# A change to a kernel

A Trainium2 kernel in raw Bass. Each change is traced through the code before it is run; then its result is given, and at the end why.

## The inputs

From the reference program:

~~~python
D_MODEL = 1024
BATCH = 1
SEQ = 256
DEPTH = 2
HEAD_DIM = 64
ROT_DIM = HEAD_DIM // 4
ROPE_THETA = 500000.0
NORM_EPS = 1e-6
NEG_INF = -1e30
MOBA_HEADS = 8
MOBA_BLOCK = 256
MOBA_TOPK = 3
MOBA_Q_CHUNK = 32
NSA_HEADS = 8
NSA_KV_HEADS = 2
NSA_GROUP = NSA_HEADS // NSA_KV_HEADS
NSA_CMP_LEN = 32
NSA_CMP_STRIDE = 16
NSA_CMP_HIDDEN = 256
NSA_SEL_BLOCK = 64
NSA_SEL_TOPK = 16
NSA_WINDOW = 512
NSA_Q_CHUNK = 32
NSA_FORCE = 1e4
DIFF_HEADS = 8
DIFF_QK_DIM = HEAD_DIM
DIFF_V_DIM = 2 * HEAD_DIM
DIFF_Q_CHUNK = 128
FFN_HIDDEN = -(-8 * D_MODEL // (3 * 256)) * 256
MOBA_W = MOBA_HEADS * HEAD_DIM
NSA_Q_W = NSA_HEADS * HEAD_DIM
NSA_KV_W = 3 * 2 * NSA_KV_HEADS * HEAD_DIM
NSA_GATE_W = 3 * NSA_HEADS
SPARSE_IN = 3 * MOBA_W + NSA_Q_W + NSA_KV_W + NSA_GATE_W
SPARSE_SPLITS = [MOBA_W, 2 * MOBA_W, 3 * MOBA_W, 3 * MOBA_W + NSA_Q_W, 3 * MOBA_W + NSA_Q_W + NSA_KV_W]
SPARSE_OUT = MOBA_W + NSA_Q_W
DIFF_OUT = DIFF_HEADS * DIFF_V_DIM
DEPTH_2 = 1
GRID_W = 64
EPS = 1e-6
def setup_inputs(seed=0):
    out = dict(first_inputs(seed))
    for name, value in second_inputs(seed + 1).items():
        if name != "x":
            out[name + "_2"] = value
    return out
def setup_inputs(seed=0):
    import zlib
    import numpy as np
    out = dict(_drawn_inputs(seed))
    spreads = {}
    factors = {'attn_norm': 3.66,
     'moba_q_norm': 8.0,
     'moba_k_norm': 8.0,
     'nsa_q_norm': 8.0,
     'nsa_k_norm': 8.0,
     'nsa_cmp_pos': 6.029,
     'diff_q_norm': 7.973,
     'diff_k_norm': 8.0,
     'diff_out_norm': 4.986,
     'ctx_2': 2.796,
     'c_ctx_2': 4.506,
     'ada_b_2': 3.192,
     'norm_g_2': 5.607,
     'dn_norm_g_2': 8.0,
     'final_g_2': 2.799}
    for name, (base, spread) in spreads.items():
        noise = np.random.default_rng([zlib.crc32(name.encode()), seed]).standard_normal(out[name].shape)
        drawn = base * np.exp(spread * noise) if base else spread * noise
        out[name] = jnp.asarray(drawn.astype(out[name].dtype))
    for name, factor in factors.items():
        out[name] = (out[name] * factor).astype(out[name].dtype)
    return out
~~~

## The kernel

This version passes the check below. Parts that the changes do not touch are left out, as marked.

~~~python
import math
from contextlib import ExitStack
import concourse.bass as bass
import numpy as np
from concourse import mybir
ALU = mybir.AluOpType
ACT = mybir.ActivationFunctionType
AX = mybir.AxisListType
F32 = mybir.dt.float32
F32R = mybir.dt.float32r
I32 = mybir.dt.int32
U32 = mybir.dt.uint32
P = 128
D = 1024
KT = D // P
S = 256
TT = S // P
EPS = 1e-6
NEG = -1e30
CW = 512
WIDE = CW // 2
AW = 2 * D
# ... lines 23 to 35 left out
DN_HEADS = 8
DN_CONV = 5
ROW = 64
NKEYS = 128
TOPK = 16
PHEADS = 8
EARLY = 64
SC = 384
class Stage:
    def __init__(self, nc, name):
        self.nc, self.name, self.stack, self.sems = nc, name, ExitStack(), []
# ... lines 47 to 50 left out
        for sem in self.sems:
# ... lines 52 to 55 left out
    def sb(self, name, shape, dtype=F32):
        return self.stack.enter_context(self.nc.sbuf_tensor(f"{self.name}_{name}", shape, dtype))
    def ps(self, name, shape):
        return self.stack.enter_context(self.nc.psum_tensor(f"{self.name}_{name}", shape, F32))
    def sem(self, name):
        self.sems.append(self.nc.alloc_semaphore(f"{self.name}_{name}"))
        return self.sems[-1]
# ... lines 63 to 67 left out
class InOrder:
    def __init__(self, engine, done):
        self.engine, self.done, self.n = engine, done, 0
# ... lines 71 to 74 left out
class Counted:
    def __init__(self, engine, done):
        self.engine, self.done, self.n = engine, done, 0
# ... lines 78 to 81 left out
    def wait(self, n):
        if n:
            self.engine.wait_ge(self.done, n)
def row_chunk(weights, chunk):
    n, c = divmod(chunk, KT)
# ... lines 87 to 98 stand in the diff
            for _, row, columns in self.vectors:
                if n * AW < columns:
                    yield row[:, n * AW:(n + 1) * AW], self.bias[n * AW:(n + 1) * AW]
    def zero(self, pool):
        for part, _ in self.parts():
            pool.memset(part, 0.0).then_inc(self.zeroed, 1)
    def load_bias(self, sp):
        for n, (part, bias) in enumerate(self.parts()):
            sp.wait_ge(self.zeroed, n + 1)
# ... lines 108 to 121 stand in the diff
            dve.wait_ge(self.bias_loaded, 16 * len(list(self.parts())))
        for silu_c, row, columns in self.vectors:
            if n * AW >= columns:
                continue
            acc = row[:, n * AW:(n + 1) * AW]
            last = dve.scalar_tensor_tensor(acc, w, silu_c[:, c:c + 1], acc, ALU.mult, ALU.add)
        last.then_inc(self.folded, 1)
class Sums:
    def __init__(self, nc, k, st, row, jobs, banks):
        self.k, self.row, self.jobs, self.banks = k, row, jobs, banks
        self.psum = st.ps("sum_psum", [P, banks, CW])
        self.summed, self.moved = (st.sem(n) for n in ("summed", "sum_moved"))
    def sum(self, pe):
        for n, j in enumerate(self.jobs):
            if n >= self.banks:
                pe.wait_ge(self.moved, n - self.banks + 1)
            pe.matmul(self.psum[:, n % self.banks, :], self.k["ones"][:], self.row[:, j * CW:(j + 1) * CW], start=True,
                      stop=True).then_inc(self.summed, 1)
    def move(self, act):
        for n, j in enumerate(self.jobs):
            act.wait_ge(self.summed, n + 1)
            act.copy(self.row[:, j * CW:(j + 1) * CW], self.psum[:, n % self.banks, :]).then_inc(self.moved, 1)
class Feed:
    def __init__(self, st, name, sources, slots):
        self.sources, self.slots, self.ring = sources, slots, len(slots)
        self.loaded = [st.sem(f"{name}_loaded{i}") for i in range(self.ring)]
    def slot(self, j):
        return self.slots[j % self.ring]
    def load(self, sp, j):
        to = self.slot(j)[:, 0:self.sources[j].shape[-1]]
        sp.dma_start(to, self.sources[j]).then_inc(self.loaded[j % self.ring], 16)
# ... lines 153 to 155 left out
    def wait(self, engine, j):
        engine.wait_ge(self.loaded[j % self.ring], 16 * (j // self.ring + 1))
def ring_slots(st, name, columns, ring=3):
    w = st.sb(name, [P, ring, columns])
    return [w[:, i, :] for i in range(ring)]
PIECES = 4
# ... lines 162 to 164 left out
        "incl": pst.sb("incl", [P, 2, P]),
# ... lines 166 to 171 left out
        "silu_c": pst.sb("silu_c", [P, 3, KT]),
# ... lines 173 to 182 left out
        ring = 4
# ... lines 184 to 187 left out
        vectors = st.ps("vectors", [P, 4, CW])
        psum = st.ps("psum", [P, 4, CW])
        slot_loaded = [st.sem(f"slot_loaded{i}") for i in range(ring)]
        pos_loaded, x_loaded, c_loaded, gains_loaded, b_loaded, filled, freq_set, reduced, tables, dve_done = (
            st.sem(n) for n in ("pos_loaded", "x_loaded", "c_loaded", "gains_loaded", "b_loaded", "filled",
                                "freq_set", "reduced", "tables", "dve_done"))
        c_ready, product, summed, squared, mean_ready, root_ready, h_ready, turned, hi_ready, copied = (
            st.sem(n) for n in ("c_ready", "product", "summed", "squared", "mean_ready", "root_ready", "h_ready",
                                "turned", "hi_ready", "copied"))
        source, bias = weights
        x = k["x"]
        silu_c = k["silu_c"][:, 0, :]
        groups = [(t, half) for t in range(TT) for half in range(2)]
        scale_first = (2, 3, 0, 1)
        block = st.block()
# ... lines 203 to 330 left out
                dve.tensor_tensor(target(k["h_lo"], n), turned_tile(n), target(k["h_hi"], n).bitcast(F32),
                                  ALU.subtract).then_inc(copied, 1)
# ... lines 333 to 357 left out
                act.copy(target(k["h_hi"], n), turned_tile(n)).then_inc(hi_ready, 1)
def normed(nc, k, name, x, g, shift, scale, out_t=None, row=None, loads=(), feeds=()):
# ... lines 360 to 364 left out
        squared, mean_ready, root_ready, h_ready, turned, copied, dve_done, hi_ready, extra = (
            st.sem(n) for n in ("squared", "mean_ready", "root_ready", "h_ready", "turned", "copied", "dve_done",
                                "hi_ready", "extra"))
        sums = Sums(nc, k, st, row[0], [row[1] + n for n in (2, 3, 0, 1)], 4) if row else None
        block = st.block()
# ... lines 370 to 376 left out
        def _(sp):
            for to, of in loads:
                sp.dma_start(to, of).then_inc(extra, 16)
            for feed in feeds:
                feed.begin(sp)
            if loads:
                sp.wait_ge(extra, 16 * len(loads))
# ... lines 384 to 391 left out
                act.copy(target(k["h_hi"] if out_t is None else out_t, n), turned_tile(n)).then_inc(hi_ready, 1)
# ... lines 393 to 407 left out
                dve.tensor_tensor(target(k["h_lo"], n), turned_tile(n), target(k["h_hi"], n).bitcast(F32),
                                  ALU.subtract).then_inc(copied, 1)
# ... lines 410 to 450 left out
def turn(nc, k, name, z, blocks, out_t, transfers=()):
    with Stage(nc, name) as st:
        banks = 6
        psum = st.ps("psum", [P, banks, CW])
        turned, copied = st.sem("turned"), st.sem("copied")
        moved = st.sem("moved")
        pairs = [blocks[i:i + 2] for i in range(0, len(blocks), 2)]
        block = st.block()
        @block.sync
        def _(sp):
            for to, of, arrived in transfers:
                sp.dma_start(to, of).then_inc(arrived, 16)
# ... lines 463 to 480 left out
        def _(dve):
            for n in range(0, len(pairs), 2):
                dve.wait_ge(turned, n + 1)
                dve.tensor_copy(*source(n)).then_inc(copied, 1)
        @block.scalar
        def _(act):
            for n in range(1, len(pairs), 2):
                act.wait_ge(turned, n + 1)
                act.copy(*source(n)).then_inc(moved, 1)
def project(nc, k, name, h_t, chunks, feed, residual=None, out=None, ada=None, row=None, loads=()):
    with Stage(nc, name) as st:
        beside = Modulation(nc, k, st, *ada) if ada else None
        sums = Sums(nc, k, st, row[0], row[1], 2) if row else None
        extra = st.sem("extra")
        halves = list(range(ada[2], ada[3])) if ada else []
        ring = feed.ring
        h_hi, h_lo = k["h_hi"], k["h_lo"]
        w_hi, w_lo = (st.sb(n, [P, 2, KT * WIDE], F32R) for n in ("w_hi", "w_lo"))
        tmp = st.sb("tmp", [P, 2, WIDE])
        psum = st.ps("psum", [P, 4, CW])
        h_hi_ready, h_split, w_hi_ready, w_split, product, taken, scaled, moved = (st.sem(n) for n in (
            "h_hi_ready", "h_split", "w_hi_ready", "w_split", "product", "taken", "scaled", "moved"))
        jobs = [(j, t) for j in range(len(chunks)) for t in range(TT)]
        block = st.block()
# ... lines 505 to 510 left out
        def low_w(engine, j):
            for p, cols in enumerate(parts(j)):
                engine.wait_ge(w_hi_ready, p + 1 if j == 0 else PIECES + j)
                engine.tensor_tensor(w_lo[:, j % 2, cols], feed.slot(j)[:, cols], w_hi[:, j % 2, cols].bitcast(F32),
                                     ALU.subtract).then_inc(w_split, 1)
                if j == 0 and h_t is not None:
                    low_h(engine, p)
# ... lines 518 to 538 left out
            def _(pool):
                beside.zero(pool)
# ... lines 541 to 610 left out
        beside = Modulation(nc, k, st, *ada)
        folds = list(range(ada[2], ada[3]))
        ring = feed.ring
        known = []
        for _, _, _, gain in groups:
            if not any(gain is g for g in known):
                known.append(gain)
        heads = [n // span for _, span, n, _ in groups for _ in range(span)]
        ends, at = {}, -1
        for group in groups:
# ... lines 621 to 624 left out
        h_hi, h_lo = k["h_hi"], k["h_lo"]
        w_hi, w_lo = (st.sb(n, [P, 2, KT * WIDE], F32R) for n in ("w_hi", "w_lo"))
        sq = st.sb("sq", [P, TT, most * HEAD])
# ... lines 628 to 630 left out
        banks = 8
        psum = st.ps("psum", [P, banks, CW])
        w_hi_ready, w_split, product, taken, moved, placed = (st.sem(n) for n in (
            "w_hi_ready", "w_split", "product", "taken", "moved", "placed"))
        gains_loaded, squared, summed, mean_ready, root_ready, factor_ready, rotated = (st.sem(n) for n in (
            "gains_loaded", "squared", "summed", "mean_ready", "root_ready", "factor_ready", "rotated"))
        jobs = [(j, t) for j in range(len(chunks)) for t in range(TT)]
        block = st.block()
# ... lines 639 to 661 left out
        def _(pool):
            beside.zero(pool)
# ... lines 664 to 683 left out
            def low_w(j):
                for p, cols in enumerate(parts(j)):
                    dve.wait_ge(w_hi_ready, p + 1 if j == 0 else PIECES + j)
                    dve.tensor_tensor(w_lo[:, j % 2, cols], feed.slot(j)[:, cols], w_hi[:, j % 2, cols].bitcast(F32),
                                      ALU.subtract).then_inc(w_split, 1)
# ... lines 689 to 743 left out
            def high_w(j):
                feed.wait(act, j)
                if j >= 2:
                    act.wait_ge(product, TT * (j - 1))
                for cols in parts(j):
                    act.copy(w_hi[:, j % 2, cols], feed.slot(j)[:, cols]).then_inc(w_hi_ready, 1)
# ... lines 750 to 791 left out
        beside = Modulation(nc, k, st, *ada)
# ... lines 793 to 812 left out
        block = st.block()
# ... lines 814 to 823 left out
        def _(pool):
            beside.zero(pool)
# ... lines 826 to 882 left out
            def fold(first, last):
                for n in range(first, last):
                    beside.fold(dve, halves[n])
# ... lines 886 to 931 left out
    pairs = []
# ... lines 933 to 939 left out
        ring = 3
# ... lines 941 to 944 left out
        ps = st.ps("ps", [P, 2, 2, CW])
        pp = st.ps("pp", [P, 2, CW])
        po = st.ps("po", [P, 2, CW])
        scored, masked, neg_max, exped, probs, turned, pt_ready, attended, stored, dve_done = (
            st.sem(n) for n in ("scored", "masked", "neg_max", "exped", "probs", "turned", "pt_ready",
                                "attended", "stored", "dve_done"))
        block = st.block()
        parts = ((0, P), (P, SC))
# ... lines 953 to 955 left out
        def _(sp):
            for feed in feeds:
                feed.begin(sp)
# ... lines 959 to 1067 left out
    ring = 3
# ... lines 1069 to 1073 left out
        py = st.ps("py", [P, TT * 2, CW])
# ... lines 1075 to 1077 left out
        gate, spare = feed_v.slot(n_tiles - 3), feed_v.slot(n_tiles - 2)
        tmp = spare.rearrange("p (a n) -> p a n", a=2)
        block = st.block()
# ... lines 1081 to 1164 left out
def chunked(source, width, first=0):
    return [(source[j], first + j * WIDE, WIDE) for j in range(width // WIDE)]
def fed(st, chunks, slots=None):
    return Feed(st, "in", [source for source, _, _ in chunks], slots or ring_slots(st, "w", KT * WIDE))
# ... lines 1169 to 1179 left out
                h_t = sb.sb("h_t", [P, KT, S])
# ... lines 1181 to 1222 left out
def feed_forward(nc, k, ins, layer, m, g, ada, row=None, loads=(), gate_row=None):
    with Stage(nc, f"ffnw{layer}") as sf:
        columns, rows = ins[f"ffn_columns{layer}"], ins[f"ffn_rows{layer}"]
        feeds = (Feed(sf, "u", [columns[i] for i in range(FFN_CHUNKS)], ring_slots(sf, "u", 2 * D)),
                 Feed(sf, "v", [rows[i] for i in range(FFN_CHUNKS)], ring_slots(sf, "v", D)))
# ... lines 1228 to 1273 left out
        def _(pool):
            beside.zero(pool)
# ... lines 1276 to 1397 left out
            def _(pe):
                made.sum(pe)
# ... lines 1400 to 1402 left out
        def _(sp):
            sp.dma_start(g[:], gain.partition_broadcast(P)).then_inc(loaded, 16)
            for feed in feeds:
                feed.begin(sp)
        @block.scalar
        def _(act):
            if gate is not None:
                act.activation(gate, gate, ACT.Silu).then_inc(gated, 1)
            act.wait_ge(mean_ready, 1)
            act.activation(ss[:], ss[:], ACT.Sqrt).then_inc(root_ready, 1)
            if made:
                made.move(act)
# ... lines 1415 to 1555 left out
            def low_w(h):
                pool.wait_ge(w_hi_ready, h + 1)
                pool.tensor_tensor(w_lo[:, h % 2, :], w[:, h % ring, :], w_hi[:, h % 2, :].bitcast(F32), ALU.subtract
                                   ).then_inc(w_split, 1)
# ... lines 1560 to 1663 left out
            def high_w(h):
                act.wait_ge(w_loaded[h % ring], 16 * (h // ring + 1))
                if h >= 2:
                    act.wait_ge(multiplied, h - 1)
                act.copy(w_hi[:, h % 2, :], w[:, h % ring, :]).then_inc(w_hi_ready, 1)
# ... lines 1669 to 1703 left out
def delta_qkv(nc, k, ins, h_t, q_t, k_t, v_t, y, feed):
    with Stage(nc, "dnqkv") as st:
# ... lines 1706 to 1716 left out
        def _(sp):
            sp.dma_start(taps[:], ins["dn_conv"]).then_inc(taps_loaded, 16)
            for b in range(ring, blocks):
                sp.wait_ge(w_split, b - ring + 1)
                feed.load(sp, b)
        @block.gpsimd
        def _(pool):
            for b in range(blocks):
                pool.wait_ge(w_hi_ready, b + 1)
                pool.tensor_tensor(w_lo[:, b % 2, :], feed.slot(b), w_hi[:, b % 2, :].bitcast(F32), ALU.subtract
                                   ).then_inc(w_split, 1)
# ... lines 1728 to 1744 left out
        def _(dve):
# ... lines 1746 to 1752 left out
            for b in range(blocks):
# ... lines 1754 to 1758 left out
                for tap in (0, 1, 3, 4):
                    s = tap - mid
                    for lo, hi, row in ((0, S, ROW), (S, XC, S)):
# ... lines 1762 to 1764 left out
                        of = psum[:, b % 4, lo:hi].rearrange("p (r w) -> p r w", w=row)[
# ... lines 1766 to 1771 left out
        def _(act):
            def high_w(b):
                feed.wait(act, b)
                if b >= 2:
                    act.wait_ge(product, b - 1)
                act.copy(w_hi[:, b % 2, :], feed.slot(b)).then_inc(w_hi_ready, 1)
            high_w(0)
            for c in range(KT):
                act.copy(h_hi[:, c, :], h_t[:, c, :]).then_inc(h_hi_ready, 1)
            high_w(1)
            for b in range(blocks):
                kind, h = b // KT, b % KT
                n = S if b < KT else XC
                to = q_t[:, h, :] if kind == 0 else (k_t, v_t)[kind - 1][h // 4][:, h % 4, 0:n]
                if b + 2 < blocks:
# ... lines 1787 to 1806 stand in the diff
        len_q = st.sb("len_q", [P, TT, DH])
# ... lines 1808 to 1844 stand in the diff
                for h in range(DN_HEADS):
                    at = t * DN_HEADS + h
# ... lines 1847 to 1885 stand in the diff
            act.wait_ge(go_ready, 3)
            act.copy(parts[:, 0:TT, 2, 0, :], to_go[:, 0:TT, 2, :]).then_inc(hi_ready, 1)
            act.activation(k_scale[:], to_go[:, :, 1, :], ACT.Exp).then_inc(exps, 1)
            act.activation(q_scale[:], to_go[:, 0:TT, 2, :], ACT.Exp).then_inc(exps, 1)
# ... lines 1890 to 1907 stand in the diff
                of = e[:, :, lo:lo + DH]
                step(dve.tensor_scalar(of, v, -1.0, None, ALU.mult))
# ... lines 1910 to 1922 stand in the diff
                                     ALU.mult).then_inc(g_ready, 1)
            dve.wait_ge(norm_logged, 2)
            step(dve.tensor_tensor(low_b[:], low_b[:], e[:, :, 0:DH], ALU.subtract))
            for d in range(2):
                heads = slice(d * DN_HEADS, (d + 1) * DN_HEADS)
# ... lines 1928 to 1951 stand in the diff
    BANKS, RING = 4, 3
    with Stage(nc, "dnmat") as st:
        dt = st.sb("dt", [P, RING, 2, 2, P])
        pick = st.sb("pick", [P, DH])
        sel = st.sb("sel", [P, DH, P], F32R)
# ... lines 1957 to 1962 stand in the diff
        sel_made, sel_ready, mask_ready, grams, summed, decays, used = (
            st.sem(n) for n in ("sel_made", "sel_ready", "mask_ready", "grams", "summed", "decays", "used"))
        rows = dg["rows"]
# ... lines 1966 to 1971 stand in the diff
                pair, h0 = units[u]
                if u >= 2:
                    pe.wait_ge(used, done_by[u - 2])
                for n in range(2):
                    for m, t in enumerate((2 * pair, 2 * pair + 1)):
# ... lines 1977 to 1987 left out
            for j, (u, d, kind) in enumerate(jobs):
# ... lines 1989 to 1994 left out
                bank = pexp[:, j % BANKS, :]
# ... lines 1996 to 2006 left out
        def _(dve):
            dve.tensor_tensor(pick[:], k["ident"][:, 0:DH], k["ident"][:, DH:2 * DH], ALU.add).then_inc(sel_made, 1)
            dve.wait_ge(sel_made, 1)
            dve.tensor_copy(sel[:], pick[:].unsqueeze(2).broadcast_to([P, DH, P])).then_inc(sel_ready, 1)
            for j, (u, d, kind) in enumerate(jobs):
                pair, h0 = units[u]
                grid = (pgram if kind else pkq)[:, u % 2, :].rearrange("p (h t s) -> p h t s", h=2, t=2)
                to = (at_m if kind else qd)[:, 2 * pair:2 * pair + 2, d, h0:h0 + 2, :].rearrange("p t h s -> p h t s")
# ... lines 2015 to 2020 stand in the diff
            act.copy(masks[:, 0], k["decay_mask"][:]).then_inc(mask_ready, 1)
            act.copy(masks[:, 1], k["strict"][:]).then_inc(mask_ready, 1)
            act.wait_ge(sel_made, 1)
            act.activation(minus[:], pick[:].unsqueeze(2).broadcast_to([P, DH, P]), ACT.Copy, scale=-1.0
# ... lines 2025 to 2183 left out
def delta_recurrence(nc, k, dg, q_t, k_t, k_tok, v_tok, inv_t, qd, o):
# ... lines 2185 to 2188 left out
    with Stage(nc, "dnrec") as st:
# ... lines 2190 to 2323 left out
        def _(dve):
            done = Counted(dve, dve_done)
            def right_side(i):
# ... lines 2327 to 2330 left out
                scaled = done.at(dve.tensor_tensor(r, four(pks[:, i % 2, :]), factor("k_scale", i), ALU.mult))
# ... lines 2332 to 2334 left out
            def finish(i):
# ... lines 2336 to 2345 left out
                if t < TT:
# ... lines 2347 to 2349 left out
                    to, inner = four(o[:, t, cols]), four(poi[:, n % 2, :])
                    if any(job[0] == t and job[2] == g for job in jobs[:i]):
                        dve.wait_ge(out_done, n)
                        part = done.at(dve.tensor_tensor(to, to, inner, ALU.add))
                        done.wait(part)
                        inner = to
                    dve.tensor_tensor(to, inner, tmp[:, n % 2], ALU.add).then_inc(out_done, 1)
            for i in range(n_jobs + 2):
                if FIRST <= i < n_jobs:
# ... lines 2359 to 2365 stand in the diff
        turned, copied, moved = st.sem("turned"), st.sem("copied"), st.sem("moved")
        jobs = [(v_t, out, t, g) for v_t, out in pairs for t in range(TILES) for g in range(2)]
# ... lines 2368 to 2373 stand in the diff
        def _(pe):
            for n, (v_t, _, t, g) in enumerate(jobs):
                if n >= banks:
                    prior = n - banks
                    pe.wait_ge(copied if prior % 2 == 0 else moved, prior // 2 + 1)
# ... lines 2379 to 2383 left out
        def _(dve):
            for n in range(0, len(jobs), 2):
                _, out, t, g = jobs[n]
                dve.wait_ge(turned, n + 1)
                dve.tensor_copy(out[:, t, g * CW:(g + 1) * CW], psum[:, n % banks, :]).then_inc(copied, 1)
        @block.scalar
        def _(act):
            for n in range(1, len(jobs), 2):
                _, out, t, g = jobs[n]
                act.wait_ge(turned, n + 1)
                act.copy(out[:, t, g * CW:(g + 1) * CW], psum[:, n % banks, :]).then_inc(moved, 1)
def delta_layer(nc, k, ins, mod, modc, free):
    x = k["x"]
    m = [mod[:, i * D:(i + 1) * D] for i in range(6)]
    with Stage(nc, "dn") as st:
        o = modc[:].rearrange("p (t d) -> p t d", t=TT)
        gate = mod[:, 0:2 * D].rearrange("p (t d) -> p t d", t=TT)
        with Stage(nc, "dna") as sa:
            q_t = free[:, TILES * D:6 * D].rearrange("p (h s) -> p h s", h=DN_HEADS)
            k_t = sa.sb("k_t", [P, DN_HEADS, XC])
            k_halves = [k_t[:, 0:4, :], k_t[:, 4:8, :]]
            v_tok = sa.sb("v_tok", [P, TILES, D])
            dg = {n: sa.sb(n, [P, TILES, DH]) for n in ("beta", "k_scale", "exp_rest", "exp_last")}
            dg["q_scale"] = sa.sb("q_scale", [P, TT, DH])
            dg["rows"] = sa.sb("rows", [P, 2 * TILES + TT, P], F32R)
            with Stage(nc, "dnb") as sb:
                h_t = sb.sb("h_t", [P, KT, XC])
                feed = Feed(sb, "qkv", [ins["dn_w_qkv"][b] for b in range(3 * KT)],
                            [free[:, i * D:(i + 1) * D] for i in range(1, 4)])
                with Stage(nc, "dnc") as sc:
                    ctx = sc.sb("ctx", [P, TT, D])
                    g = free[:, 0:D]
                    normed(nc, k, "dnorm", x, g, m[0], m[1], h_t[:, :, 0:S], row=(mod, 0),
                           loads=[(ctx[:], ins["ctx"].rearrange("(t p) d -> p t d", p=P))])
                    normed(nc, k, "dcnorm", ctx, g, None, None, h_t[:, :, S:XC], row=(modc, 0), feeds=(feed,))
                v_t = [row.rearrange("p (h s) -> p h s", h=4) for row in (modc[:, 0:2 * D], mod[:, 0:2 * D])]
                delta_qkv(nc, k, ins, h_t, q_t, k_halves, v_t, v_tok[:, 0, :].rearrange("p (a n) -> p a n", a=2), feed)
# ... lines 2421 to 2434 stand in the diff
        chunks = chunked(ins["dn_w_out"], D)
        feed = fed(st, chunks)
        head_norm(nc, k, "dnon", o, ins["dn_norm_g"], 1.0, gate=gate, row=(mod, (4, 5, 10, 11)), feeds=(feed,))
        turn(nc, k, "dnot", o, [i * P for i in range(KT)], h_t)
        project(nc, k, "dnout", h_t, chunks, feed, residual=(x, m[2]),
                loads=[(m[0], ins["norm_g2"][1].partition_broadcast(P))], row=(mod, (6, 7, 8, 9)))
def peer_scores(nc, k, ins, scores, feed, copies):
    with Stage(nc, "pq") as st:
# ... lines 2443 to 2446 left out
        h_hi, h_lo = k["h_hi"], k["h_lo"]
        w_hi, w_lo = (st.sb(n, [P, 2, KT * WIDE], F32R) for n in ("w_hi", "w_lo"))
        q_t = st.sb("q_t", [P, 16, S])
# ... lines 2450 to 2452 left out
        keys_loaded, w_hi_ready, w_split, product, q_ready, scored, stored, copied = (
            st.sem(n) for n in ("keys_loaded", "w_hi_ready", "w_split", "product", "q_ready", "scored", "stored",
# ... lines 2455 to 2469 left out
        def _(dve):
            for j in range(n_chunks):
                for p, cols in enumerate(parts(j)):
                    dve.wait_ge(w_hi_ready, p + 1 if j == 0 else PIECES + j)
                    dve.tensor_tensor(w_lo[:, j % 2, cols], feed.slot(j)[:, cols], w_hi[:, j % 2, cols].bitcast(F32),
                                      ALU.subtract).then_inc(w_split, 1)
# ... lines 2476 to 2505 left out
            def high_w(j):
                feed.wait(act, j)
                if j >= 2:
                    act.wait_ge(product, per * (j - 1))
                for cols in parts(j):
                    act.copy(w_hi[:, j % 2, cols], feed.slot(j)[:, cols]).then_inc(w_hi_ready, 1)
# ... lines 2512 to 2563 left out
            def step(instruction):
                done.wait(done.at(instruction))
# ... lines 2566 to 2802 left out
        def _(sp):
            sp.dma_start(g, ins["final_g"].partition_broadcast(P)).then_inc(loaded, 16)
            for t in range(TT):
                sp.wait_ge(ready, t + 1)
                sp.dma_start(out[t * P:(t + 1) * P, :], x[:, t, :]).then_inc(stored, 16)
            sp.wait_ge(stored, 16 * TT)
        @block.scalar
        def _(act):
            for t in range(TT):
                act.activation(junk, x[:, t, :], ACT.Square, accum_out=ss[:, t:t + 1]).then_inc(squared, 1)
                act.wait_ge(squared, t + 1)
            act.wait_ge(mean_ready, 1)
            act.activation(ss[:], ss[:], ACT.Sqrt).then_inc(root_ready, 1)
# ... lines 2816 to 2922 left out
~~~

## The check

Each version is built for the chip and then run in the instruction-level simulator with its race detector on. The run must end, and the outputs must be finite and agree with the reference within bounds. A version can fail by a data race, a semaphore race, a deadlock, NaN or inf, wrong values, a read of memory that it has not written, or a refusal by the build. The simulator fills memory that was never written with NaN and refuses most reads of bytes that still belong to an earlier tile.

## Change 1, to the kernel above

~~~diff
--- before.py
+++ after.py
@@ -87,12 +87,15 @@
     tiles = AW // WIDE
     return weights[n * tiles:(n + 1) * tiles, :, c, :].rearrange("j p n -> p j n")
 class Modulation:
-    def __init__(self, nc, k, st, weights, vectors, first, last):
+    def __init__(self, nc, k, st, weights, vectors, first, last, slots=None):
         (self.weights, self.bias), self.vectors, self.first = weights, vectors, first
         self.starts = [n for n in range(3) if first <= n * KT < last]
         self.zeroed, self.bias_loaded = st.sem("ada_zeroed"), st.sem("ada_bias_loaded")
-        self.w = st.sb("ada_w", [P, 2, AW // WIDE, WIDE])
-        self.w_loaded = [st.sem(f"ada_w_loaded{i}") for i in range(2)]
+        if slots is None:
+            w = st.sb("ada_w", [P, 2, AW])
+            slots = [w[:, i, :] for i in range(2)]
+        self.slots = slots
+        self.w_loaded = [st.sem(f"ada_w_loaded{i}") for i in range(len(slots))]
         self.folded = st.sem("ada_folded")
     def parts(self):
         for n in self.starts:
@@ -108,14 +111,15 @@
             sp.dma_start(part[0:1, :], bias.unsqueeze(0)).then_inc(self.bias_loaded, 16)
     def load(self, sp, chunk):
         at = chunk - self.first
-        if at >= 2:
-            sp.wait_ge(self.folded, at - 1)
-        sp.dma_start(self.w[:, at % 2], row_chunk(self.weights, chunk)).then_inc(self.w_loaded[at % 2], 16)
+        if at >= len(self.slots):
+            sp.wait_ge(self.folded, at - len(self.slots) + 1)
+        to = self.slots[at % len(self.slots)].rearrange("p (j n) -> p j n", n=WIDE)
+        sp.dma_start(to, row_chunk(self.weights, chunk)).then_inc(self.w_loaded[at % len(self.slots)], 16)
     def fold(self, dve, chunk):
         at = chunk - self.first
         n, c = divmod(chunk, KT)
-        w = self.w[:, at % 2].rearrange("p j n -> p (j n)")
-        dve.wait_ge(self.w_loaded[at % 2], 16 * (at // 2) + 16)
+        w = self.slots[at % len(self.slots)]
+        dve.wait_ge(self.w_loaded[at % len(self.slots)], 16 * (at // len(self.slots)) + 16)
         if at and c:
             dve.wait_ge(self.folded, at)
         if c == 0:
@@ -1787,20 +1791,18 @@
                     high_w(b + 2)
                 act.wait_ge(conved, b + 1)
                 act.activation(to, y[:, b % 2, 0:n], ACT.Silu).then_inc(silued, 1)
-def delta_gates(nc, k, ins, h_t, q_t, k_tok, dg, ada):
+def delta_gates(nc, k, ins, h_t, q_t, k_tok, dg, small, chunks, feed, out, spare):
     beta, k_scale, q_scale, exp_rest, exp_last, rows = (dg[n] for n in (
         "beta", "k_scale", "q_scale", "exp_rest", "exp_last", "rows"))
+    w, dt, la, loaded = small
     wide = [P, TILES, DH]
+    h_hi, h_lo = k["h_hi"], k["h_lo"]
     with Stage(nc, "dngate") as st:
-        w = st.sb("w", [P, KT, 2 * DH])
-        dt = st.sb("dt", [P, DH])
-        la = st.sb("la", [P, DH])
         a = st.sb("a", wide)
         e = st.sb("e", [P, TILES, 2 * DH])
         low_b = st.sb("low_b", wide)
         eps = st.sb("eps", [P, 2])
-        square_q = st.sb("square_q", [P, DN_HEADS, S])
-        square_k = st.sb("square_k", [P, 2, D])
+        square_k = st.sb("square_k", [P, 2, CW])
         sum_k = st.sb("sum_k", [P, TILES, DN_HEADS])
         log_q = st.sb("log_q", [P, TT, DN_HEADS])
         len_k = st.sb("len_k", wide)
@@ -1808,37 +1810,76 @@
         to_go = st.sb("to_go", [P, TILES, 3, DH])
         parts = st.sb("parts", [P, TILES, 3, P // DH, DH], F32R)
         zero = st.sb("zero", [P, 1])
-        pba = st.ps("pba", [P, CW])
-        pq = st.ps("pq", [P, CW])
-        pg = st.ps("pg", [P, CW])
-        pl = st.ps("pl", [P, CW])
+        ba_t = st.sb("ba_t", [P, XC])
+        stack = st.sb("stack", [P, 2 * DH])
+        w_hi, w_lo = (st.sb(n, [P, 2, KT * WIDE], F32R) for n in ("w_hi", "w_lo"))
+        for_dve, for_act = st.ps("for_dve", [P, CW]), st.ps("for_act", [P, CW])
         pr = st.ps("pr", [P, 3, CW])
-        loaded, made, product, q_squared, q_summed, k_summed, neg_abs, exp_abs, one_plus, logged, norm_logged, g_ready, \
-            sums, zeroed, go_ready, hi_ready, parts_ready, turned, rest_ready, exps, dve_done = (st.sem(n) for n in (
-                "loaded", "made", "product", "q_squared", "q_summed", "k_summed", "neg_abs", "exp_abs", "one_plus",
-                "logged", "norm_logged", "g_ready", "sums", "zeroed", "go_ready", "hi_ready", "parts_ready", "turned",
-                "rest_ready", "exps", "dve_done"))
+        banks = 3
+        pgate = st.ps("pgate", [P, banks, CW])
+        pba, pg = for_dve[:, 0:TILES * 2 * DH], for_dve[:, TILES * 2 * DH:TILES * 3 * DH]
+        pq, pl = for_act[:, 0:TT * DN_HEADS], for_act[:, TT * DN_HEADS:TT * DN_HEADS + TILES * DH]
+        made, stack_made, ba_made, ba_moved, product, k_squared, q_squared, q_summed, k_summed, neg_abs, exp_abs, one_plus, \
+            logged, norm_logged, g_ready, sums, zeroed, go_ready, hi_ready, parts_ready, turned, rest_ready, exps, \
+            dve_done = (st.sem(n) for n in (
+                "made", "stack_made", "ba_made", "ba_moved", "product", "k_squared", "q_squared", "q_summed", "k_summed", "neg_abs",
+                "exp_abs", "one_plus", "logged", "norm_logged", "g_ready", "sums", "zeroed", "go_ready", "hi_ready",
+                "parts_ready", "turned", "rest_ready", "exps", "dve_done"))
+        h_hi_ready, h_split, w_hi_ready, w_split, projected, taken, moved = (st.sem(n) for n in (
+            "h_hi_ready", "h_split", "w_hi_ready", "w_split", "projected", "taken", "moved"))
         turns = [(t, v) for t in range(TILES) for v in range(3 if t < TT else 2)]
-        beside = Modulation(nc, k, st, *ada)
+        square_q = spare.rearrange("p (h s) -> p h s", h=DN_HEADS)
+        jobs = [(j, t) for j in range(len(chunks)) for t in range(TT)]
+        ring = feed.ring
         block = st.block()
+        def pieces(j):
+            n = KT * WIDE
+            step = n // PIECES if j == 0 else n
+            return [slice(at, at + step) for at in range(0, n, step)]
         @block.sync
         def _(sp):
-            sp.dma_start(w[:].rearrange("p c n -> p (c n)"), ins["dn_w_ba"]).then_inc(loaded, 16)
-            sp.dma_start(dt[:], ins["dn_dt_bias"].partition_broadcast(P)).then_inc(loaded, 16)
-            sp.dma_start(la[:], ins["dn_a_log"].partition_broadcast(P)).then_inc(loaded, 16)
-            for chunk in range(ada[2], ada[3]):
-                beside.load(sp, chunk)
+            for j in range(ring, len(chunks)):
+                sp.wait_ge(w_split, PIECES + j - ring)
+                feed.load(sp, j)
         @block.gpsimd
         def _(pool):
             pool.memset(eps[:, 0:1], EPS).then_inc(made, 1)
             pool.memset(eps[:, 1:2], EPS * P).then_inc(made, 1)
+            for n in range(2 * TILES):
+                of = k_tok[:, n // 2, n % 2 * CW:(n % 2 + 1) * CW]
+                if n >= 2:
+                    pool.wait_ge(k_summed, n - 1)
+                pool.tensor_tensor(square_k[:, n % 2], of, of, ALU.mult).then_inc(k_squared, 1)
         @block.tensor
         def _(pe):
+            def job(n):
+                j, t = jobs[n]
+                if j:
+                    pe.wait_ge(w_split, PIECES + j)
+                if n >= banks:
+                    prior = n - banks
+                    pe.wait_ge(taken if prior % 2 == 0 else moved, prior // 2 + 1)
+                bank = pgate[:, n % banks, 0:WIDE]
+                tokens = slice(t * P, (t + 1) * P)
+                for c in range(KT):
+                    if n == 0 and c % 2 == 0:
+                        pe.wait_ge(w_split, c // 2 + 1)
+                        pe.wait_ge(h_split, c // 2 + 1)
+                    cols = slice(c * WIDE, (c + 1) * WIDE)
+                    pe.matmul(bank, h_hi[:, c, tokens], w_hi[:, j % 2, cols], start=(c == 0), stop=False)
+                    pe.matmul(bank, h_hi[:, c, tokens], w_lo[:, j % 2, cols], start=False, stop=False)
+                    last = pe.matmul(bank, h_lo[:, c, tokens], w_hi[:, j % 2, cols], start=False, stop=(c == KT - 1))
+                last.then_inc(projected, 1)
             pe.wait_ge(loaded, 48)
+            for c in range(KT):
+                group = slice(c % 4 * 2 * DH, (c % 4 + 1) * 2 * DH)
+                last = pe.matmul(pr[group, 0, :], w[:, c, :], h_t[:, c, :], start=(c < 4), stop=(c >= KT - 4))
+            last.then_inc(ba_made, 1)
+            pe.wait_ge(stack_made, 1)
+            pe.wait_ge(ba_moved, 1)
             for t in range(TILES):
-                for c in range(KT):
-                    last = pe.matmul(pba[:, t * 2 * DH:(t + 1) * 2 * DH], h_t[:, c, t * P:(t + 1) * P], w[:, c, :],
-                                     start=(c == 0), stop=(c == KT - 1))
+                last = pe.matmul(pba[:, t * 2 * DH:(t + 1) * 2 * DH], ba_t[:, t * P:(t + 1) * P], stack[:], start=True,
+                                 stop=True)
             last.then_inc(product, 1)
             pe.wait_ge(q_squared, 1)
             for t in range(TT):
@@ -1847,39 +1888,63 @@
                     last = pe.matmul(pq[:, at:at + 1], square_q[:, h, t * P:(t + 1) * P], k["ones"][:, 0:1], start=True,
                                      stop=True)
             last.then_inc(q_summed, 1)
+            for n in range(2):
+                job(n)
             pe.wait_ge(g_ready, 1)
-            for t in range(TILES):
-                for d in range(2):
-                    at = t * DH + d * DN_HEADS
-                    pe.matmul(pg[:, at:at + DN_HEADS], k["incl"][:, d, :], a[:, t, d * DN_HEADS:(d + 1) * DN_HEADS],
-                              start=True, stop=True)
+            for d in range(2):
+                heads = slice(d * DN_HEADS, (d + 1) * DN_HEADS)
+                pe.matmul(pg.rearrange("p (t n) -> p t n", t=TILES)[:, :, heads], k["incl"][:, d, :], a[:, :, heads],
+                          start=True, stop=True)
+            pe.wait_ge(norm_logged, 1)
             pe.matmul(pl[:, 0:TILES * DH], k["ones"][:], a[:].rearrange("p t n -> p (t n)"), start=True,
                       stop=True).then_inc(sums, 1)
+            for n in range(2, 5):
+                job(n)
             pe.wait_ge(parts_ready, 2)
             for n, (t, v) in enumerate(turns):
                 last = pe.transpose(pr[:, n // 4, n % 4 * P:(n % 4 + 1) * P],
                                     parts[:, t, v].rearrange("p a n -> p (a n)").bitcast(F32), k["ident"][:])
             last.then_inc(turned, 1)
+            for n in range(5, len(jobs)):
+                job(n)
         @block.scalar
         def _(act):
-            act.activation(square_q[:], q_t, ACT.Square).then_inc(q_squared, 1)
-            act.copy(zero[:], k["ident"][:, 0:1]).then_inc(zeroed, 1)
-            act.wait_ge(zeroed, 1)
-            act.activation(parts[:].rearrange("p t v a n -> p (t v a n)"), zero[:].broadcast_to([P, TILES * 3 * P]),
-                           ACT.Copy, scale=0.0).then_inc(zeroed, 1)
+            def high_w(j):
+                feed.wait(act, j)
+                if j >= 2:
+                    act.wait_ge(projected, TT * (j - 1))
+                for p, cols in enumerate(pieces(j)):
+                    act.copy(w_hi[:, j % 2, cols], feed.slot(j)[:, cols]).then_inc(w_hi_ready, 1)
+                    if j == 0:
+                        act.copy(h_hi[:, 2 * p:2 * p + 2, :], h_t[:, 2 * p:2 * p + 2, 0:S]).then_inc(h_hi_ready, 1)
+            def move(n):
+                j, t = jobs[n]
+                act.wait_ge(projected, n + 1)
+                act.copy(out[:, t, chunks[j][1]:chunks[j][1] + WIDE], pgate[:, n % banks, 0:WIDE]).then_inc(moved, 1)
+            act.activation(square_q, q_t, ACT.Square).then_inc(q_squared, 1)
+            high_w(0)
+            act.wait_ge(ba_made, 1)
+            act.copy(ba_t[:], pr[:, 0, :]).then_inc(ba_moved, 1)
+            high_w(1)
             act.wait_ge(loaded, 48)
             act.activation(la[:], la[:], ACT.Exp).then_inc(exp_abs, 1)
             act.wait_ge(neg_abs, 2)
             act.activation(beta[:], beta[:], ACT.Exp, scale=-1.0).then_inc(exp_abs, 1)
             act.activation(e[:], e[:], ACT.Exp).then_inc(exp_abs, 1)
+            act.wait_ge(one_plus, 1)
+            act.activation(e[:], e[:], ACT.Ln).then_inc(logged, 1)
             act.wait_ge(made, 2)
             act.wait_ge(q_summed, 1)
             act.activation(log_q[:].rearrange("p t h -> p (t h)"), pq[:, 0:TT * DN_HEADS], ACT.Ln, bias=eps[:, 1:2],
                            scale=float(P)).then_inc(norm_logged, 1)
-            act.wait_ge(k_summed, TILES)
+            act.wait_ge(k_summed, 2 * TILES)
             act.activation(sum_k[:], sum_k[:], ACT.Ln, bias=eps[:, 0:1]).then_inc(norm_logged, 1)
-            act.wait_ge(one_plus, 1)
-            act.activation(e[:], e[:], ACT.Ln).then_inc(logged, 1)
+            act.copy(zero[:], k["ident"][:, 0:1]).then_inc(zeroed, 1)
+            act.wait_ge(zeroed, 1)
+            act.activation(parts[:].rearrange("p t v a n -> p (t v a n)"), zero[:].broadcast_to([P, TILES * 3 * P]),
+                           ACT.Copy, scale=0.0).then_inc(zeroed, 1)
+            move(1)
+            high_w(2)
             act.wait_ge(zeroed, 2)
             act.wait_ge(go_ready, 2)
             act.copy(parts[:, :, 0:2, 0, :], to_go[:, :, 0:2, :]).then_inc(hi_ready, 1)
@@ -1890,18 +1955,38 @@
             act.wait_ge(rest_ready, 1)
             act.activation(exp_last[:].rearrange("p t n -> p (t n)"), pl[:, 0:TILES * DH], ACT.Exp).then_inc(exps, 1)
             act.activation(exp_rest[:], exp_rest[:], ACT.Exp).then_inc(exps, 1)
+            move(3)
+            high_w(3)
+            move(5)
+            move(7)
         @block.vector
         def _(dve):
             step = InOrder(dve, dve_done)
-            for t in range(TILES):
-                sq = square_k[:, t % 2]
-                step(dve.tensor_tensor(sq, k_tok[:, t], k_tok[:, t], ALU.mult))
-                dve.tensor_reduce(sum_k[:, t], sq.rearrange("p (h d) -> p h d", h=DN_HEADS), AX.X, ALU.add
-                                  ).then_inc(k_summed, 1)
-            for chunk in range(ada[2], ada[2] + 2):
-                beside.fold(dve, chunk)
+            def low_w(j):
+                for p, cols in enumerate(pieces(j)):
+                    dve.wait_ge(w_hi_ready, p + 1 if j == 0 else PIECES + j)
+                    dve.tensor_tensor(w_lo[:, j % 2, cols], feed.slot(j)[:, cols], w_hi[:, j % 2, cols].bitcast(F32),
+                                      ALU.subtract).then_inc(w_split, 1)
+                    if j == 0:
+                        dve.wait_ge(h_hi_ready, p + 1)
+                        dve.tensor_tensor(h_lo[:, 2 * p:2 * p + 2, :], h_t[:, 2 * p:2 * p + 2, 0:S],
+                                          h_hi[:, 2 * p:2 * p + 2, :].bitcast(F32), ALU.subtract).then_inc(h_split, 1)
+            def take(n):
+                j, t = jobs[n]
+                dve.wait_ge(projected, n + 1)
+                dve.tensor_copy(out[:, t, chunks[j][1]:chunks[j][1] + WIDE], pgate[:, n % banks, 0:WIDE]).then_inc(taken, 1)
+            def sum_of_squares(t):
+                for half in range(2):
+                    dve.wait_ge(k_squared, 2 * t + half + 1)
+                    dve.tensor_reduce(sum_k[:, t, 4 * half:4 * half + 4],
+                                      square_k[:, half].rearrange("p (h d) -> p h d", h=4), AX.X, ALU.add
+                                      ).then_inc(k_summed, 1)
+            dve.tensor_reduce(stack[:], k["ident"][:].rearrange("p (j n) -> p n j", n=2 * DH), AX.X, ALU.add
+                              ).then_inc(stack_made, 1)
+            low_w(0)
+            sum_of_squares(0)
             dve.wait_ge(product, 1)
-            ba = pba[:, 0:TILES * 2 * DH].rearrange("p (t n) -> p t n", t=TILES)
+            ba = pba.rearrange("p (t n) -> p t n", t=TILES)
             dve.tensor_copy(beta[:], ba[:, :, 0:DH]).then_inc(neg_abs, 1)
             step(dve.tensor_tensor(a[:], ba[:, :, DH:2 * DH], dt[:].unsqueeze(1).broadcast_to(wide), ALU.add))
             for lo, v in ((0, ba[:, :, 0:DH]), (DH, a[:])):
@@ -1910,13 +1995,15 @@
                 last = dve.tensor_tensor(of, of, v, ALU.min)
             last.then_inc(neg_abs, 1)
             step(dve.tensor_scalar(low_b[:], ba[:, :, 0:DH], 0.0, None, ALU.min))
+            sum_of_squares(1)
+            low_w(1)
             dve.wait_ge(exp_abs, 3)
             dve.tensor_scalar(e[:], e[:], 1.0, None, ALU.add).then_inc(one_plus, 1)
             step(dve.tensor_scalar(beta[:], beta[:], 1.0, None, ALU.add))
             step(dve.reciprocal(beta[:], beta[:]))
             step(dve.tensor_scalar(a[:], a[:], 0.0, None, ALU.max))
-            for chunk in range(ada[2] + 2, ada[3]):
-                beside.fold(dve, chunk)
+            sum_of_squares(2)
+            sum_of_squares(3)
             dve.wait_ge(logged, 1)
             step(dve.tensor_tensor(a[:], a[:], e[:, :, DH:2 * DH], ALU.add))
             dve.scalar_tensor_tensor(a[:], a[:], -1.0, la[:].unsqueeze(1).broadcast_to(wide), ALU.mult,
@@ -1928,24 +2015,30 @@
                 step(dve.tensor_scalar(len_k[:, :, heads], sum_k[:], -0.5, None, ALU.mult))
                 step(dve.tensor_scalar(len_q[:, :, heads], log_q[:], -0.5, None, ALU.mult))
             step(dve.tensor_tensor(low_b[:], low_b[:], len_k[:], ALU.add))
+            take(0)
             dve.wait_ge(sums, 1)
-            total = pl[:, 0:TILES * DH].rearrange("p (t n) -> p t n", t=TILES)
-            so_far = pg[:, 0:TILES * DH].rearrange("p (t n) -> p t n", t=TILES)
+            total = pl.rearrange("p (t n) -> p t n", t=TILES)
+            so_far = pg.rearrange("p (t n) -> p t n", t=TILES)
             dve.tensor_tensor(to_go[:, :, 0], so_far, len_k[:], ALU.subtract).then_inc(go_ready, 1)
             dve.tensor_tensor(to_go[:, :, 1], so_far, low_b[:], ALU.add).then_inc(go_ready, 1)
             dve.tensor_tensor(to_go[:, 0:TT, 2], so_far[:, 0:TT], len_q[:], ALU.add).then_inc(go_ready, 1)
             dve.wait_ge(go_ready, 3)
             dve.tensor_tensor(exp_rest[:], total, to_go[:, :, 0], ALU.subtract).then_inc(rest_ready, 1)
+            take(2)
+            low_w(2)
             dve.wait_ge(hi_ready, 2)
             dve.tensor_tensor(parts[:, :, 0:2, 1, :], to_go[:, :, 0:2, :], parts[:, :, 0:2, 0, :].bitcast(F32),
                               ALU.subtract).then_inc(parts_ready, 1)
             dve.tensor_tensor(parts[:, 0:TT, 2, 1, :], to_go[:, 0:TT, 2, :], parts[:, 0:TT, 2, 0, :].bitcast(F32),
                               ALU.subtract).then_inc(parts_ready, 1)
+            take(4)
+            low_w(3)
             dve.wait_ge(turned, 1)
             dve.wait_ge(exps, 4)
             for v, n in ((0, 4), (1, 4), (2, len(turns) - 8)):
                 step(dve.tensor_copy(rows[:, 4 * v:4 * v + n, :], pr[:, v, 0:n * P].rearrange("p (n s) -> p n s", n=n)))
-def delta_matrices(nc, k, dg, q_t, k_t, at_m, qd):
+            take(6)
+def delta_matrices(nc, k, dg, q_t, k_t, at_m, qd, ada, spare):
     units = [(pair, h) for pair in range(TILES // 2) for h in range(0, DN_HEADS, 2)]
     jobs = [(u, d, kind) for u, (pair, _) in enumerate(units) for d in range(2) for kind in ((0, 1) if pair == 0 else (1,))]
     done_by = [sum(1 for j in jobs if j[0] <= u) for u in range(len(units))]
@@ -1957,6 +2050,8 @@
         minus = st.sb("minus", [P, DH, P], F32R)
         eye = st.sb("eye", [P, P], F32R)
         masks = st.sb("masks", [P, 2, 2, P], F32R)
+        beside = Modulation(nc, k, st, *ada, slots=[spare])
+        fold_after = {3 + 6 * n: chunk for n, chunk in enumerate(range(ada[2], ada[3]))}
         pgram = st.ps("pgram", [P, 2, CW])
         pkq = st.ps("pkq", [P, 2, CW])
         pexp = st.ps("pexp", [P, BANKS, CW])
@@ -1966,6 +2061,10 @@
         block = st.block()
         def row_of(t, v):
             return 3 * t + v if t < TT else 3 * TT + 2 * (t - TT) + v
+        @block.sync
+        def _(sp):
+            for chunk in range(ada[2], ada[3]):
+                beside.load(sp, chunk)
         @block.tensor
         def _(pe):
             def gram(u):
@@ -2015,6 +2114,8 @@
                 dve.wait_ge(grams, u + 1)
                 dve.wait_ge(decays, j + 1)
                 dve.tensor_tensor(to, grid, dt[:, j % RING], ALU.mult).then_inc(used, 1)
+                if j in fold_after:
+                    beside.fold(dve, fold_after[j])
         @block.scalar
         def _(act):
             act.copy(eye[:], k["ident"][:]).then_inc(mask_ready, 1)
@@ -2359,7 +2460,7 @@
                     right_side(i)
                 if i >= 2:
                     finish(i - 2)
-def turn_back(nc, k, name, pairs, feeds):
+def turn_back(nc, k, name, pairs, feeds, transfers=()):
     with Stage(nc, name) as st:
         banks = 6
         psum = st.ps("psum", [P, banks, CW])
@@ -2368,6 +2469,8 @@
         block = st.block()
         @block.sync
         def _(sp):
+            for to, of, arrived in transfers:
+                sp.dma_start(to, of).then_inc(arrived, 16)
             for feed in feeds:
                 feed.begin(sp)
         @block.tensor
@@ -2421,14 +2524,21 @@
                 k_tok = free[:, 0:TILES * D].rearrange("p (t d) -> p t d", t=TILES)
                 chunks = chunked(ins["dn_w_gate"], D)
                 with Stage(nc, "dnw") as sf:
-                    feed = fed(sf, chunks)
-                    turn_back(nc, k, "dnv", [(v_t, v_tok), (k_halves, k_tok)], (feed,))
-                    project(nc, k, "dngp", h_t[:, :, 0:S], chunks, feed, out=gate)
-                delta_gates(nc, k, ins, h_t, q_t, k_tok, dg,
-                            ((ins["ada_w2"], ins["ada_b2"]), [(k["silu_c"][:, 1, :], mod, 6 * D)], 20, 24))
+                    feed = fed(sf, chunks, ring_slots(sf, "w", KT * WIDE, 2))
+                    w_ba = sf.sb("w_ba", [P, KT, 2 * DH])
+                    dt, la = (sf.sb(n, [P, DH]) for n in ("dt", "la"))
+                    ba_loaded = sf.sem("ba_loaded")
+                    turn_back(nc, k, "dnv", [(v_t, v_tok), (k_halves, k_tok)], (feed,), transfers=[
+                        (w_ba[:].rearrange("p c n -> p (c n)"), ins["dn_w_ba"], ba_loaded),
+                        (dt[:], ins["dn_dt_bias"].partition_broadcast(P), ba_loaded),
+                        (la[:], ins["dn_a_log"].partition_broadcast(P), ba_loaded)])
+                    delta_gates(nc, k, ins, h_t, q_t, k_tok, dg,
+                                (w_ba, dt, la, ba_loaded), chunks, feed, gate,
+                                modc[:])
             at_m = sa.sb("at_m", [P, TILES, 2, DN_HEADS, P])
             qd = sa.sb("qd", [P, TT, 2, DN_HEADS, P])
-            delta_matrices(nc, k, dg, q_t, k_t, at_m, qd)
+            delta_matrices(nc, k, dg, q_t, k_t, at_m, qd,
+                           ((ins["ada_w2"], ins["ada_b2"]), [(k["silu_c"][:, 1, :], mod, 6 * D)], 20, 24), modc[:])
             delta_inverse(nc, k, at_m)
             delta_recurrence(nc, k, dg, q_t, k_t, k_tok, v_tok, at_m, qd, o)
         h_t = st.sb("o_t", [P, KT, S])
~~~

### Trace

1. Hunks in order.
   - `Modulation` takes `slots`, and `load`/`fold` go modulo `len(self.slots)`.
   - `delta_gates` loses its own DMAs and folds. It gains the gate projection (`w_hi`, `w_lo`, `pgate`, `h_hi`, `h_lo`, new semaphores), a packed beta/alpha product through `pr`, `ba_t` and `stack`, squares on gpsimd, `square_q` in `spare`, and shared banks `for_dve` and `for_act`.
   - `delta_matrices` gains a sync block and four folds.
   - `turn_back` gains `transfers`.
   - `delta_layer` uses a ring of 2, drops `project`, and passes `modc[:]` twice.

2. `Modulation` default. `ada_w` [P, 2, AW] with AW=2048 holds the same bytes as [P, 2, 8, 256]. `to` is viewed as p, 8, 256, matching `row_chunk`. With two slots, `at - len(self.slots) + 1` is `at - 1` and the fold wait is `16 * (at // 2) + 16`, both as before. Old callers are unchanged.

3. One slot in `delta_matrices`. Chunks 20..23 give at 0..3. Load 1 waits `folded` 1, load 3 waits 3; folds wait `w_loaded[0]` at 16, 32, 48, 64. Each DMA is issued only after the fold that waited for the previous one, so no two DMAs in flight share the count. Are all folds reached? There are 8 units; pair 0 has 4 jobs per unit and pair 1 has 2, so 16+8=24 jobs. The keys 3, 9, 15, 21 all fall below 24. `c` is 4..7 with n=2, so `acc` is `mod[:, 4096:6144]`, clear of `gate` in `mod[:, 0:2048]`; no bias part is needed, since `starts` is empty.

4. `modc` lifetimes. The view of `o` with t=TT, together with `modc[:, 0:2 * D]`, gives 2048 columns, so `square_q` is 8 by 256 = S. `v_t` in `modc` is consumed by `turn_back`, `square_q` by `dngate`, the ada slot by `dnmat`; `o` is written later by the recurrence. Each use is a separate stage. The stage exit is left out, and successive stages already hand bytes over this way.

5. PSUM. `for_dve` 1 + `for_act` 1 + `pr` 3 + `pgate` 3 = 8 banks, exactly the limit.

6. Packed product. `pr[group, 0, :]` takes 32 partitions at 0, 32, 64, 96 and 512 columns, one bank; c=0..3 start and c=4..7 stop. Do four open groups clear each other in one bank? The Trainium skill's PSUM page limits the clear to the bank times the quadrants written, and each group has its own quadrant. Start partition 96 is among the column tile positions the tensor engine page names. `stack[p, n]` sums ident over j, so it is 1 where p mod 32 = n, and `ba_t.T @ stack` adds the four partial sums. The value is right.

7. Order of that path. PE waits `loaded` 48 (three DMAs of 16), then increments `ba_made`; ACT copies and increments `ba_moved`; PE then waits `stack_made` and `ba_moved`. `dt` on DVE is read after `product`, which follows `loaded` 48 on PE. `la` on ACT waits 48 itself. The transposes reuse `pr` only after the `ba_moved` wait.

8. Shared banks. `pg` is written after `g_ready`. Does DVE still read `pba` then? Its last read is the `low_b` minimum under `step`, well before `g_ready` in DVE's FIFO. The earlier unsignalled minimum into `e` precedes `neg_abs` 2, on which ACT's overwrite of `e` already rests.
   `pl` is written after `norm_logged` 1, the first of two increments by ACT, and that one is `log_q`'s, the reader of `pq`. DVE reads `pl` after `sums`, ACT reads it after `rest_ready`, so those two do not meet in the bank.
   The strided `pg` product covers all t for one d; both products start and stop alone in disjoint columns.

9. Squares. Pool n=2 waits `k_summed` 1, n=7 waits 6: the reduction of n-2. DVE waits `2 * t + half + 1`, values 1..8, with slot `half` = n%2. ACT waits `k_summed` 8 = `2 * TILES`.

10. Feed and splits. Four chunks, ring 2. `w_split` is 4 after j=0, then 5, 6, 7. load(2) waits 4 and load(3) waits 5; each proves both ACT's and DVE's reading of the slot, since DVE waited `w_hi_ready`. Job 0 waits piece by piece: step 512 is two c's. `high_w(2)` waits `projected` 2 (jobs 0, 1), `high_w(3)` waits 4, so both slots of `w_hi` and `w_lo` are free when rewritten.

11. `pgate` ring. Job 3 waits `taken` 1, job 4 `moved` 1, job 5 `taken` 2, job 6 `moved` 2, job 7 `taken` 3. DVE takes 0, 2, 4, 6 and ACT moves 1, 3, 5, 7, so the counts fit.

12. Deadlock?
   - ACT runs `square_q`, `high_w(0)`, `ba_moved`, `high_w(1)`, all reachable from preloaded slots.
   - DVE's `low_w(1)` precedes `one_plus`, and ACT has already passed `high_w(1)`.
   - PE does jobs 0, 1, then waits `g_ready`. DVE needs `logged`, which ACT gives before the `q_summed` wait.
   - DVE's take(0) frees job 3; `sums` comes before job 2; take(2) needs job 2 only.
   - Job 4 needs w_split 6 from `low_w(2)`, which needs `high_w(2)`, after move(1).
   - `hi_ready` 2 comes from ACT after `go_ready` 3. DVE signals `parts_ready` 2 before take(4).
   - `low_w(3)` needs `high_w(3)`, after move(3) and job 3.
   - PE transposes, then job 5; job 6 needs 7 in `w_split`; take(6) and move(7) end it. `exps` reaches 4 before move(3). No cycle.

13. Space. `dngate`: 32768 for the splits, 4096, 2048, 6144 for `parts`, about 2500 small; `dnw`: 16384 + 1152. About 65100 bytes, against 24576 + 32768 + 2048 = 59392 for the old `project` peak, so growth is near 5.7 KB. The persistent tiles are partly left out, so the full total cannot be formed. The tiles that show (`h_t`, `k_t`, `v_tok`, `mod`, `modc`, `free` at its used width, x, h splits, `dg`) come to roughly 137 KB beside it, leaving several KB. A residual risk.

14. Legality. Pool touches only SBUF (`k_tok`, `square_k`). The reductions are float32. Names `loaded`, `ring`, `pieces` are bound, and `step` inside `pieces` is local.

15. Weighing. No fault follows from the printed lines. The riskiest new access is `pg` and `pl` sharing banks with `pba` and `pq`; `pe.wait_ge(g_ready, 1)` and `pe.wait_ge(norm_logged, 1)` close it. If something were to break, SBUF space would come first. The forecast is a pass.

Verdict before the run: it passes the check (chance of passing: 82 in 100).

### Result

The version passed the check. It also gave the right result on a Trainium2 chip.

## Why change 1 passed

A near version failed with a data race:

~~~text
PsumBankConflict: PSUM bank conflict (core 0): PE WRITE(dngate_for_act) and the earlier Activation READ(dngate_for_act) both use PSUM bank 1, partitions 0-31, and nothing orders them: the earlier instruction is Activation instruction #646 and engine PE is only synchronized with Activation instructions through #645.
Prior Instruction I-10887 : ACT Activation wait:S[dngate_q_summed]>=1 out=[dt.float32@dngate_log_q_set:[[16, 128], [1, 16]]] in=[dt.float32@dngate_for_act_set:[[512, 128], [1, 16]], dt.float32@dngate_eps_set+1:[[2, 128], [1, 1]], 128, 0] func=ActivationFunctionType.Ln  update:S[dngate_norm_logged]++1
[cut]
~~~

From that version to this one:

~~~diff
--- before.py
+++ after.py
@@ -1896,4 +1896,5 @@
                 pe.matmul(pg.rearrange("p (t n) -> p t n", t=TILES)[:, :, heads], k["incl"][:, d, :], a[:, :, heads],
                           start=True, stop=True)
+            pe.wait_ge(norm_logged, 1)
             pe.matmul(pl[:, 0:TILES * DH], k["ones"][:], a[:].rearrange("p t n -> p (t n)"), start=True,
                       stop=True).then_inc(sums, 1)
~~~

The easiest place to break is the merging of four PSUM tiles into two banks. `pq` and `pl` are now slices of `for_act`, and `pba` and `pg` of `for_dve`. In the earlier kernel `pq` and `pl` had their own banks, and ACT's `log_q` Ln also came before the `logged` Ln. The change moves `logged` ahead of `log_q`, so `g_ready`, which DVE gives after `dve.wait_ge(logged, 1)`, no longer covers ACT's read of `pq`.

The near version shows this. Its message names the PE write to `dngate_for_act`, probably the `pl` matmul, against I-10887, ACT's Ln into `log_q`, instruction #646. PE was synchronized only through #645, likely the `logged` Ln. The added `pe.wait_ge(norm_logged, 1)` waits for that Ln's own increment, so the read is finished before `pl` is written.

The columns differ, yet the bank is shared. The rule, from the message and from the Trainium skill's PSUM page, is that two engines must be ordered per bank and 32-partition quadrant.

`for_dve` is safe because DVE reads `pba` before it signals `g_ready`, on which PE waits before writing `pg`.

The trace in hindsight. The forecast was right. Step 8 decided it: it noted that `pl` is written after `norm_logged` 1, "the first of two increments by ACT", the increment of the reader of `pq`. The near version's message confirms this closing line.

Recounted: 24 jobs with folds at 3, 9, 15 and 21; 8 PSUM banks; `w_split` 4 to 7; `pgate` waits up to `taken` 3; about 65100 bytes against 59392. 

Step 4 rested on the left-out stage exit, and step 13 could not form the full space total. The passing result settles both doubts, and the chip run also gave the right result.

To carry over. When separate PSUM tiles are merged into one bank, or an engine's instructions around a semaphore are reordered, check that each later writer of the bank and quadrant waits, directly or through another engine's wait, on an increment given by every other engine's last read of it, or by a later compute instruction of that engine, even at disjoint columns.
